# A change to a kernel

A Trainium2 kernel in Tile for eight cores. Each change is traced through the code before it is run; then its result is given, and at the end why.

## The inputs

From the reference program:

~~~python
D_MODEL = 1024
BATCH = 1
SEQ = 1024
DEPTH = 2
CHUNK = 64
N_META = 16
N_PAD = CHUNK - N_META
N_MIXERS = 2
RMS_EPS = 1e-6
L2_EPS = 1e-6
GDN_QK_HEADS = 8
GDN_V_HEADS = 16
GDN_HEAD_DIM = 128
GDN_CONV = 4
GDN_KEY_DIM = GDN_QK_HEADS * GDN_HEAD_DIM
GDN_VAL_DIM = GDN_V_HEADS * GDN_HEAD_DIM
GDN_QKV_DIM = 2 * GDN_KEY_DIM + GDN_VAL_DIM
GDN_IN = GDN_QKV_DIM + GDN_VAL_DIM + 2 * GDN_V_HEADS
ML_HEADS = 4
ML_QK_DIM = 128
ML_V_DIM = 256
ML_GATE_CAP = 15.0
ML_QK_TOT = ML_HEADS * ML_QK_DIM
ML_V_TOT = ML_HEADS * ML_V_DIM
ML_IN = 2 * ML_QK_TOT + 2 * ML_V_TOT + 2 * ML_HEADS
FFN_DIM = 2816
FFN_CONV = 3
N_GDN_LAYERS = (DEPTH + 1) // 2
N_ML_LAYERS = DEPTH // 2
kernel_name = "hybrid_gdn_mlstm_convffn_trunk"
_drawn_inputs = setup_float32
def setup_float32(seed: int = 0) -> dict:
    key = jax.random.key(0)
    ks = jax.random.split(key, 20)
    f32 = jnp.float32
    nrm = lambda k, shape, s: jax.random.normal(k, shape, f32) * s
    x = nrm(ks[0], (BATCH, SEQ, D_MODEL), 1.0)
    meta_tokens = nrm(ks[1], (N_META, D_MODEL), 1.0)
    norm_w = 1.0 + nrm(ks[2], (DEPTH, 4, D_MODEL), 0.05)
    gdn_w_in = nrm(ks[3], (N_GDN_LAYERS, D_MODEL, GDN_IN), D_MODEL ** -0.5)
    gdn_conv_w = nrm(ks[4], (N_GDN_LAYERS, GDN_CONV, GDN_QKV_DIM), GDN_CONV ** -0.5)
    gdn_a_log = jnp.log(jax.random.uniform(ks[5], (N_GDN_LAYERS, GDN_V_HEADS), f32, 1.0, 16.0))
    dt = jnp.exp(jax.random.uniform(ks[6], (N_GDN_LAYERS, GDN_V_HEADS), f32, np.log(1e-3), np.log(1e-1)))
    gdn_dt_bias = dt + jnp.log(-jnp.expm1(-dt))
    gdn_norm_w = 1.0 + nrm(ks[7], (N_GDN_LAYERS, GDN_HEAD_DIM), 0.05)
    gdn_w_out = nrm(ks[8], (N_GDN_LAYERS, GDN_VAL_DIM, D_MODEL), GDN_VAL_DIM ** -0.5)
    ml_w_in = nrm(ks[9], (N_ML_LAYERS, D_MODEL, ML_IN), D_MODEL ** -0.5)
    ig_b = nrm(ks[10], (N_ML_LAYERS, ML_HEADS), 0.1)
    fg_b = jnp.linspace(3.0, 6.0, ML_HEADS, dtype=f32)[None] + nrm(ks[11], (N_ML_LAYERS, ML_HEADS), 0.1)
    ml_gate_b = jnp.concatenate([ig_b, fg_b], -1)
    ml_norm_w = 1.0 + nrm(ks[12], (N_ML_LAYERS, ML_V_TOT), 0.05)
    ml_w_out = nrm(ks[13], (N_ML_LAYERS, ML_V_TOT, D_MODEL), ML_V_TOT ** -0.5)
    ffn_w_up = nrm(ks[14], (DEPTH, D_MODEL, 2 * FFN_DIM), D_MODEL ** -0.5)
    ffn_conv_w = nrm(ks[15], (DEPTH, FFN_CONV, 2 * FFN_DIM), FFN_CONV ** -0.5)
    ffn_conv_b = nrm(ks[16], (DEPTH, 2 * FFN_DIM), 0.01)
    ffn_w_down = nrm(ks[17], (DEPTH, FFN_DIM, D_MODEL), FFN_DIM ** -0.5)
    return {"x": x, "meta_tokens": meta_tokens, "norm_w": norm_w,
            "gdn_w_in": gdn_w_in, "gdn_conv_w": gdn_conv_w, "gdn_a_log": gdn_a_log,
            "gdn_dt_bias": gdn_dt_bias, "gdn_norm_w": gdn_norm_w, "gdn_w_out": gdn_w_out,
            "ml_w_in": ml_w_in, "ml_gate_b": ml_gate_b, "ml_norm_w": ml_norm_w, "ml_w_out": ml_w_out,
            "ffn_w_up": ffn_w_up, "ffn_conv_w": ffn_conv_w, "ffn_conv_b": ffn_conv_b, "ffn_w_down": ffn_w_down}
def setup_float32(seed=0):
    import zlib
    import numpy as np
    out = dict(_drawn_inputs(seed))
    spreads = {}
    factors = {'ffn_conv_b': 4.202}
    for name, (base, spread) in spreads.items():
        noise = np.random.default_rng([zlib.crc32(name.encode()), seed]).standard_normal(out[name].shape)
        drawn = base * np.exp(spread * noise) if base else spread * noise
        out[name] = __import__('jax').numpy.asarray(drawn.astype(out[name].dtype))
    for name, factor in factors.items():
        out[name] = (out[name] * factor).astype(out[name].dtype)
    return out
def setup_inputs():
    return {k: jnp.asarray(v).astype(jnp.bfloat16) for k, v in setup_float32(0).items()}
~~~

## The kernel

This version passes the check below. Parts that the changes do not touch are left out, as marked.

~~~python
import math
import concourse.bass as bass
from concourse import mybir
F32 = mybir.dt.float32
BF = mybir.dt.bfloat16
AF = mybir.ActivationFunctionType
OP = mybir.AluOpType
D = 1024
NM = 16
EPS = 1e-6
HALF = 512
FF = 352
def input_shard_spec():
    return {}
def kernel(tc, ins, outs):
    nc = tc.nc
    out = outs[0]
    G = [list(range(8))]
    pid = nc.partition_id()
    V, S, P, T, Q = nc.vector, nc.scalar, nc.gpsimd, nc.tensor, nc.sync
    from contextlib import ExitStack
    es = ExitStack()
# ... lines 23 to 29 left out
    def nosync(a, b):
        tc.add_manual_dep(a.ins, b.ins.name, mybir.DependencyInfo(mybir.DependencyClass.NoSync, mybir.DependencyReason.DATA), reason="act table order")
    def pin():
        i = S.preload_act_table_set("natural_log_exp_and_others")
        if last_silu[0] is not None:
            nosync(i, last_silu[0])
        pin_ins[0] = i
    def act(o, i, f, **kw):
        r = S.activation(o, i, f, **kw)
        if f == AF.Silu:
            if last_lnexp[0] is not None:
                nosync(r, last_lnexp[0])
            last_silu[0] = r
        elif f in (AF.Ln, AF.Exp):
            if pin_ins[0] is not None:
                nosync(r, pin_ins[0])
            last_lnexp[0] = r
        return r
    def mm_ps(dt=F32, n=512):
        return psm.tile([128, n], dt, name="mm", tag="mm", bufs=4)
    def sm_ps():
        return psm.tile([128, 512], F32, name="sm", tag="sm", bufs=1)
    def acc_ps(i):
        return psm.tile([128, 512], F32, name=f"acc{i}", tag=f"acc{i}", bufs=1)
    def gt_ps(dt=F32, n=512):
        return psm.tile([128, n], dt, name="gt", tag="gt", bufs=1)
    def acc_bf(i):
        return psm.tile([128, 1024], BF, name=f"acc{i}", tag=f"acc{i}", bufs=1)
# ... lines 58 to 60 left out
    decA = g1.tile([128, 18, 128], BF, name="decA")
    egA = g1.tile([128, 18, 128], BF, name="egA")
    decB = g1.tile([128, 18, 128], BF, name="decB")
    gtA = g1.tile([128, 18], F32, name="gtA")
    xpool = ExitStack()
    xp = xpool.enter_context(tc.sbuf_pool(name="xp", bufs=1, side="right"))
    xm = xp.tile([16, D], BF, name="xm")
    Q.dma_start(out=xm[:], in_=ins["meta_tokens"][:, :])
    nwr = xp.tile([64, 128], BF, name="nwr")
    xt = []
    for t in range(8):
        a = xp.tile([128, D], BF, name=f"xt{t}", tag="xt", bufs=8)
# ... lines 73 to 76 left out
    win = xp.tile([128, 8, 516], BF, name="win")
    hslot = wp.tile([128, 16, D], BF, name="hslot", tag="wout")
# ... lines 79 to 82 left out
    def wsl(ap2, c0, n):
        return ap2[:, bass.ds(c0, n)].rearrange("(k p) c -> p k c", p=128)
    gall = xp.tile([128, 8, 32], BF, name="gall")
# ... lines 86 to 88 left out
    cwr = xp.tile([4, 512], BF, name="cwr")
# ... lines 90 to 93 left out
    alb = xp.tile([128, 16], BF, name="alb")
    dtb = xp.tile([128, 16], BF, name="dtb")
# ... lines 96 to 99 left out
    gnr = xp.tile([2, 128], BF, name="gnr")
    Q.dma_start(out=gnr[0:1, :], in_=ins["gdn_norm_w"][0:1, :])
    Q.dma_start(out=gnr[1:2, :], in_=ins["ml_norm_w"][0:1, bass.ds(pid * 128, 128)])
    xo = xp.tile([128, D], BF, name="xo")
    Q.dma_start(out=xo[0:64, :], in_=x2[bass.ds(pid * 64, 64), :])
    Q.dma_start(out=xo[64:128, :], in_=x2[bass.ds(pid * 64 + 512, 64), :])
    mo = xp.tile([2, D], BF, name="mo")
    Q.dma_start(out=mo[:], in_=ins["meta_tokens"][bass.ds(pid * 2, 2), :])
    fr = []
    for i in range(2):
        a = xp.tile([4, 704], BF, name=f"fr{i}")
# ... lines 111 to 114 left out
    def load_up(i, gt_=None):
        w = wp.tile([128, 8, 704], BF, name=f"wup{i}", tag="wup")
        u = ins["ffn_w_up"][i]
        if gt_:
            gt_(w[0:1, 7, 0:2])
            gt_(w[0:1, 7, 702:704])
        Q.dma_start(out=w[:, :, 0:FF], in_=wsl(u, pid * FF, FF))
        Q.dma_start(out=w[:, :, FF:704], in_=wsl(u, pid * FF + 2816, FF))
        return w
    JS = [(0, 128), (128, 128), (256, 96)]
    def load_down(i, gt_=None):
        u = ins["ffn_w_down"][i].rearrange("(s c) d -> c s d", c=FF)
        ws = []
        for j, (c0, n) in enumerate(JS):
            w = wdpool.tile([128, 8, D], BF, name=f"wd{i}{j}", tag=f"wd{j}")
            for h in range(2):
                if gt_:
                    gt_(w[0:1, 4 * h, 0:2], 2 * j + h)
                Q.dma_start(out=w[0:n, 4 * h:4 * h + 4, :], in_=u[c0:c0 + n, 4 * h:4 * h + 4, :])
            ws.append(w)
        return ws
    wup0 = load_up(0)
    mlw = ins["ml_w_in"][0]
    hd = pid // 2
    mall = cst.tile([128, 8, 8], BF, name="mall")
    Q.dma_start(out=mall[:], in_=mlw[:, 3072:3080].rearrange("(k p) c -> p k c", p=128))
    mgb = cst.tile([128, 8], BF, name="mgb")
    Q.dma_start(out=mgb[:], in_=ins["ml_gate_b"][0].partition_broadcast(128))
    pin()
    ident = cst.tile([128, 128], BF, name="ident")
    identf = cst.tile([128, 128], F32, name="identf")
    triU = cst.tile([128, 128], F32, name="triU")
    strL = cst.tile([128, 128], F32, name="strL")
    strLb = cst.tile([128, 128], BF, name="strLb")
    triUb = cst.tile([128, 128], BF, name="triUb")
    blk = cst.tile([128, 4, 32], BF, name="blk")
    lmc = cst.tile([128, 5, 32], BF, name="lmc")
    x2m = cst.tile([128, 32], BF, name="x2m")
    mneg = cst.tile([128, 4, 128], BF, name="mneg")
    mnegf = cst.tile([128, 128], F32, name="mnegf")
    ones = cst.tile([128, 128], BF, name="ones")
    onesf = cst.tile([128, 128], F32, name="onesf")
    vmask = cst.tile([128, 9], F32, name="vmask")
    eps_t = cst.tile([128, 1], F32, name="eps_t")
    qsc_t = cst.tile([128, 1], F32, name="qsc_t")
# ... lines 160 to 163 left out
    def sel(ap, pattern, base, cm, op, fill):
        P.affine_select(out=ap, in_=ap, compare_op=op, fill=fill, base=base, pattern=pattern, channel_multiplier=cm)
# ... lines 166 to 177 left out
    def nw(i, n, k):
        return nwc[:, (i * 4 + n) * 8 + k:(i * 4 + n) * 8 + k + 1]
    gbt = cst.tile([128, 2], F32, name="gbt")
    def prep_ml(after):
        Q.dma_start(out=mwin[:, :, 0:128], in_=wsl(mlw, hd * 128, 128))
        Q.dma_start(out=mwin[:, :, 128:256], in_=wsl(mlw, hd * 128 + 512, 128))
        Q.dma_start(out=mwin[:, :, 256:384], in_=wsl(mlw, pid * 128 + 1024, 128))
        Q.dma_start(out=mwin[:, :, 384:512], in_=wsl(mlw, pid * 128 + 2048, 128))
        P.tensor_copy(wmg[:, :, 0:1], mall[:, :, bass.ds(hd, 1)])
        P.tensor_copy(wmg[:, :, 32:33], mall[:, :, bass.ds(hd + 4, 1)])
        P.tensor_copy(gbt[:, 0:1], mgb[:, bass.ds(hd, 1)])
        P.tensor_copy(gbt[:, 1:2], mgb[:, bass.ds(hd + 4, 1)])
        for k in range(8):
            nosync(V.tensor_scalar(out=mwin[:, k, :], in0=mwin[:, k, :], scalar1=nw(1, 0, k), scalar2=None, op0=OP.mult), after)
            V.tensor_scalar(out=wmg[:, k, :], in0=wmg[:, k, :], scalar1=nw(1, 0, k), scalar2=None, op0=OP.mult)
    def fold_up(w, i, after=None):
        for k in range(8):
            r = V.tensor_scalar(out=w[:, k, :], in0=w[:, k, :], scalar1=nw(i, 2, k), scalar2=None, op0=OP.mult)
            if after is not None:
                nosync(r, after)
    def rsqrt_act(dst, src, n_mean, bias2=0.0, tmp=None):
        p = src.shape[0]
        tmp = src if tmp is None else tmp
        act(tmp, src, AF.Ln, bias=eps_t[0:p, :], scale=1.0 / n_mean)
        act(dst, tmp, AF.Exp, bias=bias2, scale=-0.5)
    nwc = cst.tile([128, 64], F32, name="nwc")
# ... lines 204 to 206 left out
    ssx = cst.tile([128, 9], F32, name="ssx")
    rsx = cst.tile([128, 9], F32, name="rsx")
    V.memset(ssx[:], 1.0)
    tlist = [(xm, 16, 0)] + [(xt[t], 128, t + 1) for t in range(8)]
    for grp in ([0, 1, 2], [3, 4], [5, 6], [7, 8]):
        for ti in grp:
            a, p, c = tlist[ti]
            junk = xp.tile([128, D], BF, name="junk", tag="junk", bufs=2)
# ... lines 215 to 220 left out
        for ti in grp:
            a, p, c = tlist[ti]
            xn = xp.tile([128, D], BF, name="xn", tag="xn", bufs=2)
# ... lines 224 to 238 left out
    colw = cst.tile([128, 18], F32, name="colw")
# ... lines 240 to 246 left out
    for i in range(2):
        c = cst.tile([128, 6, 4], F32, name=f"fcw{i}")
# ... lines 249 to 257 left out
    NA, NB = 66, 64
    hsA = res.tile([128, 8, NA], F32, name="hsA")
    hsB = res.tile([128, 8, NB], F32, name="hsB")
# ... lines 261 to 273 left out
    GRP = [(0, 16), (16, 512), (528, 512)]
    def proj_mm(ps, c0, M, col, n):
        for k in range(8):
            T.matmul(ps[0:M, 0:n], win[:, k, c0:c0 + M], hT[:, k, col:col + n], start=(k == 0), stop=(k == 7))
    dg = xp.tile([128, 16, 128], BF, name="dg")
    for i in range(16):
        P.tensor_scalar(out=dg[:, i, :], in0=ident[:], scalar1=colw[:, i:i + 1], scalar2=None, op0=OP.mult)
    kq = g1.tile([128, 9, 2, 128], BF, name="kq")
    vT = g1.tile([128, 9, 2, 128], BF, name="vT")
    V.memset(kq[:, 0, :, :], 0.0)
    V.memset(vT[:, 0, :, :], 0.0)
    zs = g1.tile([128, 2, 1040], BF, name="zs")
# ... lines 286 to 288 left out
    def grid(t, sl, gi):
        if gi == 0:
            return t[:, 0, sl, 0:16]
        return t[:, 1 + 4 * (gi - 1):5 + 4 * (gi - 1), sl, :]
    sil = xp.tile([128, 2, 1040], BF, name="sil")
    def proj_raw(ct):
        raws[ct] = xp.tile([128, 1043], BF, name="raw", tag="raw", bufs=3)
        V.memset(raws[ct][:, 0:3], 0.0)
        for gi, (c0, n) in enumerate(GRP):
            ps = mm_ps()
            proj_mm(ps, 128 * ct, 128, c0, n)
            if ct == 3:
                S.copy(raws[ct][:, 3 + c0:3 + c0 + n], ps[:, 0:n])
            else:
                V.tensor_copy(raws[ct][:, 3 + c0:3 + c0 + n], ps[:, 0:n])
    def conv_silu(ct):
        for gi, (c0, n) in enumerate(GRP):
            ps = mm_ps()
            for tap in range(4):
                T.matmul(ps[:, 0:n], dg[:, 4 * ct + tap, :], raws[ct][:, c0 + tap:c0 + tap + n], start=(tap == 0), stop=(tap == 3))
            if ct < 2:
                act(sil[:, ct, c0:c0 + n], ps[:, 0:n], AF.Silu)
            else:
                pv = ps[:, 0:n] if gi == 0 else ps[:].rearrange("p (c t) -> p c t", c=4)
                act(grid(vT, ct - 2, gi), pv, AF.Silu)
# ... lines 314 to 316 left out
        c0, n = (0, 16) if c == 0 else (16 + 128 * (c - 1), 128)
        for k in range(8):
            T.matmul(gpv[0:n, c, :], hT[:, k, c0:c0 + n], win[:, k, 512:516], start=(k == 0), stop=(k == 7))
    gsb = g1.tile([128, 9, 4], F32, name="gsb")
# ... lines 321 to 324 left out
    beta = g1.tile([128, 9, 2], F32, name="beta")
    nbeta = g1.tile([128, 9, 2], F32, name="nbeta")
    gcol = g1.tile([128, 9, 2], F32, name="gcol")
    gt1 = g1.tile([128, 9, 2], F32, name="gt1")
    gt2 = g1.tile([128, 9, 2], F32, name="gt2")
    alv = g1.tile([128, 2], F32, name="alv")
    dtv = g1.tile([128, 2], F32, name="dtv")
# ... lines 332 to 351 left out
    ghl = g1.tile([128, 2, 18], F32, name="ghl")
    ghb = g1.tile([128, 18], BF, name="ghb")
# ... lines 354 to 356 left out
    eg = g1.tile([128, 36], F32, name="eg")
    act(eg[:], ps[:, 0:36], AF.Exp)
    bexp = g1.tile([128, 18], F32, name="bexp")
# ... lines 360 to 363 left out
    gtri = xp.tile([128, 2, 18, 128], BF, name="gtri")
# ... lines 365 to 367 left out
    for i in range(0, 18, 4):
        nm = min(4, 18 - i)
        W = 128 * nm
# ... lines 371 to 381 left out
    def dec_t():
        for i0 in (0, 8, 16):
            pst = mm_ps(BF, 1024)
            for i in range(i0, min(i0 + 8, 18)):
                T.transpose(pst[:, 128 * (i - i0):128 * (i - i0) + 128], decA[:, i, :], ident[:])
            for i in range(i0, min(i0 + 8, 18)):
                V.scalar_tensor_tensor(out=decB[:, i, :], in0=pst[:, 128 * (i - i0):128 * (i - i0) + 128], scalar=nbf[:, i:i + 1], in1=strLb[:], op0=OP.mult, op1=OP.mult)
# ... lines 389 to 396 left out
    for gi, (c0, n) in enumerate(GRP):
        for ct in (1, 0):
            sq = g1.tile([128, 512], BF, name="sq", tag="sq", bufs=2)
# ... lines 400 to 402 left out
            rb = g1.tile([128, 512], BF, name="rb", tag="rb", bufs=2)
# ... lines 404 to 415 left out
    for s in (1, 2, 4, 8, 16):
        m = xp.tile([128, 128], BF, name=f"lm{s}")
# ... lines 418 to 434 left out
    def z_proj():
        for gi, (c0, n) in enumerate(GRP):
            for h in range(2):
                ps = sm_ps()
                for k in range(8):
                    T.matmul(ps[:, 0:n], winz[:, k, 128 * h:128 * h + 128], hT[:, k, c0:c0 + n], start=(k == 0), stop=(k == 7))
                S.copy(zs[:, h, c0:c0 + n], ps[:, 0:n])
                yield
    xpool.close()
    rA = res.tile([128, 8, 2, NA], BF, name="rA")
    rB = res.tile([128, 8, 2, NB], BF, name="rB")
    oA = [res.tile([128, 8, NA], BF, name=f"oA{h}") for h in range(2)]
    oB = [res.tile([128, 8, NB], BF, name=f"oB{h}") for h in range(2)]
    oraw = g1.tile([128, 2, 1040], BF, name="oraw")
    St = [None]
    def a2a(dst, src):
        with tc.collective(replica_groups=G, shared_outs=[d for d in dst], sems=len(dst)) as cc:
            incs = []
            for i, (d, s) in enumerate(zip(dst, src)):
                incs.append(cc.remote_dma_broadcast_einops(d, s, remote_sem=cc.sems[i], rearrange="R p S f -> S p R f"))
            for i, d in enumerate(dst):
                cc.wait_inc(cc.sems[i], incs[i], acquire=[d])
    def bc(ap, shape):
        return ap.to_broadcast(shape)
    YB = {}
    yc = [0]
    def y_tiles(g2):
        for s_ in (32, 64):
            YB[s_] = [g2.tile([128, 4, 128], BF, name=f"Y{s_}_{b}") for b in range(3)]
            for t_ in YB[s_]:
                for m in range(4):
                    P.tensor_copy(t_[:, m, :], ident[:])
    def chunk_prep(cs, g2, pst_f, E_=V):
# ... lines 468 to 470 left out
        W = nm * 128
        kta = g2.tile([128, 4, 256], BF, name="kta", tag="kta", bufs=4)
        uw = g2.tile([128, 4, 256], BF, name="uw", tag="uw", bufs=4)
        PQ = g2.tile([128, 4, 256], BF, name="PQ", tag="PQ", bufs=4)
# ... lines 475 to 485 left out
        Nn = g2.tile([128, 4, 128], BF, name="Nn", tag="Nn", bufs=3)
# ... lines 487 to 493 left out
        def t4(name, bufs):
            return g2.tile([128, 4, 128], BF, name=name, tag=name, bufs=bufs)
        def tc_(name, bufs):
            return g2.tile([128, 4, 32], BF, name=name, tag=name, bufs=bufs)
        def expand(o, c):
            V.tensor_tensor(out=o[:, 0:nm].rearrange("p m (b t) -> p m b t", b=4), in0=bc(c[:, 0:nm].unsqueeze(2), [128, nm, 4, 32]),
                            in1=bc(blk[:].unsqueeze(1), [128, nm, 4, 32]), op=OP.mult)
        def mv(p, w):
            return p[:, 0:nm * w].rearrange("p (m t) -> p m t", t=w)
# ... lines 503 to 520 left out
        def scl(i):
            if i >= nm:
                return
            kp = pst[:, 128 * (i // 2):128 * (i // 2) + 128]
            vp = pst[:, 256 + 128 * i:384 + 128 * i]
            S.mul(rhsb[:, i, 128:256], kp, bexp[:, m0 + i:m0 + i + 1])
            S.mul(rhsb[:, i, 0:128], vp, betaf[:, m0 + i:m0 + i + 1])
            V.tensor_scalar(out=kta[:, i, 0:128], in0=kp, scalar1=eg[:, 18 + m0 + i:19 + m0 + i], scalar2=None, op0=OP.mult)
# ... lines 529 to 549 left out
        for s in (32, 64):
            Y = YB[s][yi]
# ... lines 552 to 594 left out
    CH = {}
    def scan(cs, ps_st, ps_o):
        for c in cs:
            kta, uw, PQ, m = CH[c]
            if c < 8:
                ps = ps_st()
                for h in range(2):
                    sl = slice(128 * h, 128 * h + 128)
                    if c > 0:
                        T.matmul(ps[:, sl], PQ[:, m + h, 0:128], St[c][:, h, :], start=True, stop=False)
                    T.matmul(ps[:, sl], kta[:, m + h, 0:128], uw[:, m + h, 0:128], start=(c == 0), stop=True)
                Sn = g1.tile([128, 2, 128], BF, name="Sn", tag="Sn", bufs=3)
                S.copy(Sn[:].rearrange("p h t -> p (h t)"), ps[:, 0:256])
                St.append(Sn)
            w = 16 if c == 0 else 128
            ps = ps_o()
            for h in range(2):
                o = ps[:, w * h:w * h + w]
                if c > 0:
                    T.matmul(o, St[c][:, h, :], PQ[:, m + h, 128:256], start=True, stop=False)
                T.matmul(o, uw[:, m + h, 0:128], kta[:, m + h, 128:128 + w], start=(c == 0), stop=True)
            k0 = 0 if c == 0 else 16 + 128 * (c - 1)
            S.copy(oraw[:, :, k0:k0 + w], ps[:, 0:2 * w].rearrange("p (h t) -> p h t", h=2))
            yield
    def run(gens):
        gens = list(gens)
        while gens:
            for g in list(gens):
                if next(g, StopIteration) is StopIteration:
                    gens.remove(g)
    def o_norm(h, col, n):
        src = oraw[:, h, col:col + n]
        sq = g1.tile([128, 512], BF, name="sq", tag="sq", bufs=2)
        V.tensor_mul(sq[:, 0:n], src, src)
        p2 = mm_ps()
        T.matmul(p2[:, 0:n], ones[:], sq[:, 0:n], start=True, stop=True)
        z = zs[:, h, col:col + n]
        act(p2[:, 0:n], p2[:, 0:n], AF.Ln, bias=eps_t[:], scale=1.0 / 128.0)
        rb = g1.tile([128, 512], BF, name="rb", tag="rb", bufs=2)
        act(rb[:, 0:n], p2[:, 0:n], AF.Exp, scale=-0.5)
        ob = g1.tile([128, 512], BF, name="ob", tag="ob", bufs=1)
        V.tensor_mul(ob[:, 0:n], src, rb[:, 0:n])
        return ob, z
    def gdn_out(half):
        for h in range(2):
            ob, z = o_norm(h, 16 + 512 * half, 512)
            dst = (oA if half == 0 else oB)[h]
            V.tensor_mul(dst[:, :, 0:64], ob[:].rearrange("p (s f) -> p s f", s=8), z.rearrange("p (s f) -> p s f", s=8))
            if half == 0:
                ob, z = o_norm(h, 0, 16)
                V.tensor_mul(dst[:, :, 64:66], ob[:, 0:16].rearrange("p (s f) -> p s f", s=8), z.rearrange("p (s f) -> p s f", s=8))
        r = rA if half == 0 else rB
        a2a([r[:, :, h, :] for h in range(2)], [(oA if half == 0 else oB)[h][:] for h in range(2)])
# ... lines 648 to 651 left out
    hgA = wlate.tile([128, 8, 8, NA], BF, name="hgA")
    hgB = wlate.tile([128, 8, 8, NB], BF, name="hgB")
    HS = [hsA, hsB]
    NT = [NA, NB]
    HG = [hgA, hgB]
    hn = [res.tile([128, 8, NT[i]], BF, name=f"hn{i}") for i in range(2)]
    def sumsq(src, n, tag):
        sq = res.tile([128, 8, NA], BF, name="sqr", tag="sqr", bufs=2)
        if isinstance(src, list):
            for i, s in enumerate(src):
                act(sq[:, 4 * i:4 * i + 4, 0:n], s, AF.Square)
        else:
            act(sq[:, :, 0:n], src, AF.Square)
        p = sm_ps()
        for k in range(8):
            T.matmul(p[:, 0:n], ones[:], sq[:, k, 0:n], start=(k == 0), stop=(k == 7))
        r = res.tile([128, NA], F32, name="rsv", tag="rsv", bufs=4)
        rsqrt_act(r[:, 0:n], p[:, 0:n], D)
        return r
    def mix_tail(half, accs, li, ni, last=False, late_ag=False):
        n = NT[half]
        av = [a[:, 0:4 * n].rearrange("p (k t) -> p k t", k=4) for a in accs]
        tmp = res.tile([128, 8, NA], F32, name="mtmp", tag="mtmp", bufs=1)
        hs = HS[half]
        w0 = (li * 4 + ni) * 8
        for i in range(2):
            V.tensor_tensor(out=tmp[:, 4 * i:4 * i + 4, 0:n], in0=av[i], in1=bc(nwc[:, w0 + 4 * i:w0 + 4 * i + 4].unsqueeze(2), [128, 4, n]), op=OP.mult)
        r1 = sumsq(av, n, "a")
        V.tensor_tensor(out=tmp[:, :, 0:n], in0=tmp[:, :, 0:n], in1=bc(r1[:, 0:n].unsqueeze(1), [128, 8, n]), op=OP.mult)
        if last:
            V.tensor_add(hn[half][:], hs[:], tmp[:, :, 0:n])
            return
        V.tensor_add(hs[:], hs[:], tmp[:, :, 0:n])
        r2 = sumsq(hs[:], n, "b")
        hni = V.tensor_tensor(out=hn[half][:], in0=hs[:], in1=bc(r2[:, 0:n].unsqueeze(1), [128, 8, n]), op=OP.mult)
        if late_ag:
            return hni
        ag(half)
    def ag(half):
        hg = HG[half]
        with tc.collective(replica_groups=G, shared_outs=[hg[:]], sems=1) as cc:
            inc = cc.remote_dma_broadcast_einops(hg[:].rearrange("p r k t -> p r (k t)"), hn[half][:].rearrange("p k t -> p (k t)"), remote_sem=cc.sems[0], repeat="R p f -> S p R f")
            cc.wait_inc(cc.sems[0], inc, acquire=[hg[:]])
    def hview(half, k):
        return HG[half][:, :, k, 0:64]
    def hmeta(k):
        return hgA[:, :, k, 64:66]
    def ffn(li, wup, last):
        fs = ExitStack()
        f1 = fs.enter_context(tc.sbuf_pool(name=f"f{li}", bufs=1, reuse_waits="tile"))
        ra = [[f1.tile([128, 8, NT[half]], BF, name=f"ra{half}{j}") for j in range(3)] for half in range(2)]
        us = []
        for t in range(6):
            u = f1.tile([128, 1042], BF, name=f"u{t}")
            V.memset(u[:, 0:2], 0.0)
            us.append(u)
        actv = [[f1.tile([128, 8, NT[half]], BF, name=f"act{half}{j}") for j in range(3)] for half in range(2)]
        cw = fcw[li]
        def up(half):
            for j, (c0, M) in enumerate(JS):
                for u in range(2):
# ... lines 713 to 715 left out
                    for k in range(8):
                        T.matmul(ps[0:M, :], wup[:, k, cs:cs + M], hview(half, k), start=(k == 0), stop=(k == 7))
                    S.copy(us[t][0:M, 18 + 512 * half:530 + 512 * half], ps[0:M, :])
                    if half == 0:
                        ps = mm_ps()
                        for k in range(8):
                            T.matmul(ps[0:M, 0:16], wup[:, k, cs:cs + M], hmeta(k), start=(k == 0), stop=(k == 7))
                        S.copy(us[t][0:M, 2:18], ps[0:M, 0:16])
                lo, n = (0, 528) if half == 0 else (528, 512)
                cv = []
                for u in range(2):
                    t = 3 * u + j
                    w = lambda a: cw[0:M, t, a:a + 1]
                    us_ = us[t]
                    c1 = f1.tile([128, 528], F32, name="c1", tag="c1", bufs=3)
                    c2 = c1
                    c3 = f1.tile([128, 528], BF, name="c3", tag="c3", bufs=3)
                    act(c1[0:M, 0:n], us_[0:M, lo:lo + n], AF.Identity, scale=w(0), bias=w(3))
                    V.scalar_tensor_tensor(out=c2[0:M, 0:n], in0=us_[0:M, lo + 1:lo + 1 + n], scalar=w(1), in1=c1[0:M, 0:n], op0=OP.mult, op1=OP.add)
                    V.scalar_tensor_tensor(out=c3[0:M, 0:n], in0=us_[0:M, lo + 2:lo + 2 + n], scalar=w(2), in1=c2[0:M, 0:n], op0=OP.mult, op1=OP.add)
                    cv.append(c3)
                sg = f1.tile([128, 528], BF, name="sg", tag="sg", bufs=1)
                eg_ = f1.tile([128, 528], F32, name="eg_", tag="c1", bufs=3)
# ... lines 739 to 745 left out
                if half == 0:
                    V.tensor_mul(a[0:M, :, 64:66], sg[0:M, 0:16].rearrange("p (s f) -> p s f", s=8), cv[1][0:M, 0:16].rearrange("p (s f) -> p s f", s=8))
                a2a([ra[half][j][0:M]], [a[0:M]])
                yield
        def down(half, wd):
            n = NT[half]
            accs = [acc_ps(0), acc_ps(1)] if half == 0 else [gt_ps(), mm_ps()]
            for j, (c0, M) in enumerate(JS):
                for dt in range(8):
                    o = accs[dt // 4][:, (dt % 4) * n:(dt % 4) * n + n]
                    for s in range(8):
                        T.matmul(o, wd[j][0:M, s, 128 * dt:128 * dt + 128], ra[half][j][0:M, s, :],
                                 start=(j == 0 and s == 0 and dt % 4 == 0), stop=(j == 2 and s == 7 and dt % 4 == 3), skip_group_check=True)
            return mix_tail(half, accs, li, 3, last, late_ag=True)
        return up, down, fs, ra
    def gdn_a():
        yield from scan(range(5), lambda: acc_ps(0), lambda: acc_ps(1))
        gdn_out(0)
        yield
    def out_proj(half):
        n = NT[half]
        r = (rA, rB)[half]
        accs = [acc_ps(0), acc_ps(1)]
        for dt in range(8):
            o = accs[dt // 4][:, (dt % 4) * n:(dt % 4) * n + n]
            for kt in range(16):
                T.matmul(o, wout[:, kt, 128 * dt:128 * dt + 128], r[:, kt // 2, kt % 2, :], start=(kt == 0), stop=(kt == 15))
        return accs
    y_tiles(g2)
    run([chunk_prep([0, 1], g2, lambda: acc_bf(0), P), chunk_prep([2, 3], g2, lambda: acc_bf(1), P), chunk_prep([4], g2, lambda: gt_ps(BF, 1024), P)])
    run([z_proj()])
    for h in range(2):
        for c0, n in GRP:
            z = zs[:, h, c0:c0 + n]
            e = g1.tile([128, 512], F32, name="ze", tag="ze", bufs=1)
            act(e[:, 0:n], z, AF.Exp, scale=-1.0)
            act(e[:, 0:n], e[:, 0:n], AF.Ln, bias=1.0)
            sgz = g1.tile([128, 512], BF, name="ob", tag="ob", bufs=1)
            act(sgz[:, 0:n], e[:, 0:n], AF.Exp, scale=-1.0)
            V.scalar_tensor_tensor(out=z, in0=z, scalar=gnw, in1=sgz[:, 0:n], op0=OP.mult, op1=OP.mult)
    wout = wp.tile([128, 16, D], BF, name="wout", tag="wout")
    wo = ins["gdn_w_out"][0].rearrange("(k p) d -> p k d", p=128)
    for i in range(4):
        Q.dma_start(out=wout[:, 4 * i:4 * i + 4, :], in_=wo[:, 4 * i:4 * i + 4, :])
    fold_up(wup0, 0)
    run([gdn_a(), chunk_prep([5, 6], g2, lambda: gt_ps(BF, 1024)), chunk_prep([7, 8], g2, lambda: mm_ps(BF, 1024))])
    up0, down0, fs0, ra0 = ffn(0, wup0, False)
    run([scan(range(5, 9), mm_ps, mm_ps)])
    oacc = out_proj(0)
    gdn_out(1)
    mix_tail(0, oacc, 0, 1)
    mix_tail(1, out_proj(1), 0, 1)
    g2p.close()
    gp.close()
    mwp = ExitStack()
    mwpool = mwp.enter_context(tc.sbuf_pool(name="mwp", bufs=1, side="right", reuse_waits="tile"))
    mwin = mwpool.tile([128, 8, 512], BF, name="mwin")
    wmg = mwpool.tile([128, 8, 33], BF, name="wmg")
    V.memset(wmg[:], 0.0)
    wdp = ExitStack()
    wdpool = wdp.enter_context(tc.sbuf_pool(name="wdp", bufs=1, side="right", reuse_waits="tile"))
    def dgate(ap, src):
        Q.dma_start(out=ap, in_=src)
    def gate(ap):
        dgate(ap, hgB[0:1, 7, 7, 62:64])
    wd0 = load_down(0, lambda ap, i: dgate(ap, hgA[0:1, 7, 7, 62:64]) if i < 2 else gate(ap))
    run([up0(0)])
    mixa = down0(0, wd0)
    ub = up0(1)
    run([ub])
    ag(0)
    for q in range(4):
        dgate(mwin[0:1, 7, 128 * q:128 * q + 2], ra0[0][2][0:1, 7, 62:64])
    prep_ml(mixa)
    gps_ = ExitStack()
    mgp = gps_.enter_context(tc.sbuf_pool(name="mgp", bufs=1, side="right", reuse_waits="tile"))
    Rd = mgp.tile([128, 8, 128], F32, name="Rd")
    fl = mgp.tile([128, 1040], F32, name="fl")
    Rb = mgp.tile([128, 1040], F32, name="Rb")
    lrow = mgp.tile([1, 2, 529], F32, name="lrow")
    erow = mgp.tile([1, 2, 529], F32, name="erow")
    bb = mgp.tile([1, 528], F32, name="bb")
    mrow = mgp.tile([1, 528], F32, name="mrow")
    gb2 = mgp.tile([1, 2], F32, name="gb2")
    zr = mgp.tile([1, 1], F32, name="zr")
    c15 = mgp.tile([1, 1], F32, name="c15")
    Rd0 = mgp.tile([16, 16], F32, name="Rd0")
    cjc = mgp.tile([128, 9], F32, name="cjc")
    pad = mgp.tile([1, 1], F32, name="pad")
# ... lines 835 to 837 left out
    def ml_gates(half, banks):
        bi = [0]
        def nb():
            bi[0] += 1
            return banks[(bi[0] - 1) % len(banks)]()
        c1 = 1 if half == 0 else 5
        m0 = 16 if half == 0 else 0
        n = 512 + m0
        ne = n + (1 if half == 0 else 0)
        p = nb()
        for k in range(8):
            T.matmul(p[0:33, :], wmg[:, k, :], hview(half, k), start=(k == 0), stop=(k == 7))
        for g in range(2):
            act(erow[:, g, m0:n], p[32 * g:32 * g + 1, :], AF.Exp, scale=2.0 / 15.0, bias=gb2[:, g:g + 1])
        if half == 0:
            p = nb()
            for k in range(8):
                T.matmul(p[0:33, 0:16], wmg[:, k, :], hmeta(k), start=(k == 0), stop=(k == 7))
            for g in range(2):
                act(erow[:, g, 0:16], p[32 * g:32 * g + 1, 0:16], AF.Exp, scale=2.0 / 15.0, bias=gb2[:, g:g + 1])
                act(erow[:, g, 528:529], zr[:], AF.Exp, bias=gb2[:, g:g + 1])
        er = erow[:, :, 0:ne]
        act(er, er, AF.Ln, bias=1.0)
        act(er, er, AF.Exp, scale=-1.0)
        V.tensor_scalar(out=lrow[:, 0, 0:ne], in0=erow[:, 0, 0:ne], scalar1=-30.0, scalar2=15.0, op0=OP.mult, op1=OP.add)
        ef = erow[:, 1, 0:ne]
        act(ef, ef, AF.Exp, scale=30.0, bias=c15[:])
        act(ef, ef, AF.Ln, bias=1.0)
        V.tensor_scalar(out=lrow[:, 1, 0:ne], in0=ef, scalar1=-1.0, scalar2=None, op0=OP.mult)
        li, lf = lrow[:, 0, 0:n], lrow[:, 1, 0:n]
        b_, m_ = bb[:, 0:n], mrow[:, 0:n]
        if half == 0:
            V.scalar_tensor_tensor(out=pad[:], in0=lrow[:, 1, 528:529], scalar=48.0, in1=lrow[:, 0, 528:529], op0=OP.mult, op1=OP.max)
        V.tensor_tensor_scan(out=m_, data0=lf, data1=li, initial=(pad[:] if half == 0 else mrow[:, 527:528]), op0=OP.add, op1=OP.max)
        V.tensor_tensor_scan(out=b_, data0=lf, data1=zr[:].to_broadcast([1, n]), initial=(0.0 if half == 0 else bb[:, 527:528]), op0=OP.add, op1=OP.add)
        V.tensor_sub(lf, b_, m_)
        V.tensor_sub(li, li, b_)
        g0 = 16 + 512 * half
        p = nb()
        T.matmul(p[:, :], onesf[0:1, :], lf[:, m0:n], start=True, stop=True)
        S.copy(Rb[:, g0:g0 + 512], p[:, :])
        if half == 0:
            p = nb()
            T.matmul(p[:, 0:16], onesf[0:1, :], lf[:, 0:16], start=True, stop=True)
            T.matmul(p[:, 16:32], onesf[0:1, :], m_[:, 0:16], start=True, stop=True)
            T.matmul(p[0:16, 32:33], li[:, 0:16], onesf[0:1, 0:1], start=True, stop=True)
            S.copy(Rb[:, 0:16], p[:, 0:16])
            act(fl[:, 0:16], p[:, 16:32], AF.Exp, scale=-1.0)
            V.tensor_copy(cjc[0:16, 0:1], p[0:16, 32:33])
            V.tensor_tensor(out=Rd0[:], in0=Rb[0:16, 0:16], in1=mnegf[0:16, 0:16], op=OP.add)
        p = nb()
        for i in range(4):
            T.matmul(p[:, i:i + 1], li[:, m0 + 128 * i:m0 + 128 * i + 128], onesf[0:1, 0:1], start=True, stop=True)
        V.tensor_copy(cjc[:, c1:c1 + 4], p[:, 0:4])
        rdi = V.tensor_tensor(out=Rd[:, 4 * half:4 * half + 4, :], in0=Rb[:, g0:g0 + 512].rearrange("p (c t) -> p c t", c=4), in1=bc(mnegf[:].unsqueeze(1), [128, 4, 128]), op=OP.add)
        p = nb()
        T.matmul(p[:, :], onesf[0:1, :], m_[:, m0:n], start=True, stop=True)
        act(fl[:, g0:g0 + 512], p[:, :], AF.Exp, scale=-1.0)
        return rdi
    wup1 = load_up(1, lambda ap: dgate(ap, hgA[0:1, 7, 7, 62:64]))
    down0(1, wd0)
    ml_gates(0, [lambda: acc_ps(0), lambda: acc_ps(1)])
    ag(1)
    fs0.close()
    mwo = wp.tile([128, 8, D], BF, name="mwo", tag="wout")
    for i in range(2):
        gate(mwo[0:1, 4 * i + 3, D - 2:D])
        Q.dma_start(out=mwo[:, 4 * i:4 * i + 4, :], in_=ins["ml_w_out"][0].rearrange("(k p) d -> p k d", p=128)[:, 4 * i:4 * i + 4, :])
    wd1 = load_down(1, lambda ap, j: gate(ap))
    ms = ExitStack()
    m1 = ms.enter_context(tc.sbuf_pool(name="m1", bufs=1, reuse_waits="tile"))
    qk = m1.tile([128, 2, 1040], BF, name="qk")
    og = m1.tile([128, 1040], BF, name="og")
    vt = m1.tile([128, 9, 128], BF, name="vt")
    vch = m1.tile([128, 1040], BF, name="vch")
    def ml_proj(gi, ct):
        c0, n = GRP[gi]
        ps = mm_ps()
        for k in range(8):
            rhs = hmeta(k) if gi == 0 else hview(gi - 1, k)
            T.matmul(ps[:, 0:n], mwin[:, k, 128 * ct:128 * ct + 128], rhs, start=(k == 0), stop=(k == 7))
        if ct == 0:
            S.mul(qk[:, 0, c0:c0 + n], ps[:, 0:n], 128.0 ** -0.5)
        elif ct == 1:
            S.copy(qk[:, 1, c0:c0 + n], ps[:, 0:n])
        elif ct == 2:
            S.copy(vch[:, c0:c0 + n], ps[:, 0:n])
        else:
            e = m1.tile([128, 512], F32, name="oe", tag="oe", bufs=1)
            V.tensor_scalar(out=e[:, 0:n], in0=ps[:, 0:n], scalar1=-40.0, scalar2=None, op0=OP.max)
            act(e[:, 0:n], e[:, 0:n], AF.Exp, scale=-1.0)
            act(e[:, 0:n], e[:, 0:n], AF.Ln, bias=1.0)
            act(og[:, c0:c0 + n], e[:, 0:n], AF.Exp, scale=-1.0)
            V.tensor_scalar(out=og[:, c0:c0 + n], in0=og[:, c0:c0 + n], scalar1=mnw, scalar2=None, op0=OP.mult)
    def ml_vt(grp):
        ps = mm_ps(BF, 1024)
        for i, c in enumerate(grp):
            k0, n = (0, 16) if c == 0 else (16 + 128 * (c - 1), 128)
            T.transpose(ps[0:n, 128 * i:128 * i + 128], vch[:, k0:k0 + n], ident[:])
            S.copy(vt[0:n, c, :], ps[0:n, 128 * i:128 * i + 128])
    mh = [m1.tile([128, 8, NT[i]], BF, name=f"mh{i}") for i in range(2)]
    mg = [m1.tile([128, 8, NT[i]], BF, name=f"mg{i}") for i in range(2)]
    rh = [m1.tile([128, 8, NT[i]], BF, name=f"rh{i}") for i in range(2)]
    rg = [m1.tile([128, 8, NT[i]], BF, name=f"rg{i}") for i in range(2)]
    def attend(units, n, q0, num, den):
        for ui, (j, st, dia) in enumerate(units):
# ... lines 944 to 948 left out
            E = m1.tile([128, 512], BF, name="E", tag="E", bufs=3)
# ... lines 950 to 955 left out
            wD = m1.tile([128, 512], BF, name="wD", tag="wD", bufs=3)
# ... lines 957 to 960 left out
    def finish_h(n, q0, num, den, dst):
        dab = m1.tile([128, 512], F32, name="dab", tag="dab", bufs=1)
        act(dab[:, 0:n], den[:, 0:n], AF.Abs)
        V.tensor_tensor(out=dab[:, 0:n], in0=dab[:, 0:n], in1=fl[:, q0:q0 + n], op=OP.max)
        act(dab[:, 0:n], dab[:, 0:n], AF.Ln)
        act(dab[:, 0:n], dab[:, 0:n], AF.Exp, scale=-1.0)
        V.tensor_tensor(out=dst, in0=num[:, 0:n].rearrange("p (s f) -> p s f", s=8), in1=dab[:, 0:n].rearrange("p (s f) -> p s f", s=8), op=OP.mult)
    def ml_meta():
        V.tensor_copy(mg[0][:, :, 64:66], og[:, 0:16].rearrange("p (s f) -> p s f", s=8))
        pm = gt_ps()
        attend([(0, 0, Rd0[:])], 16, 0, pm[:, 0:16], pm[:, 16:32])
        finish_h(16, 0, pm[:, 0:16], pm[:, 16:32], mh[0][:, :, 64:66])
    def ml_att(half):
        q0 = 16 + 512 * half
        V.tensor_copy(mg[half][:, :, 0:64], og[:, q0:q0 + 512].rearrange("p (s f) -> p s f", s=8))
        num, den = acc_ps(0), acc_ps(1)
        units = [(0, 0, None)]
        for j in range(1, 5 + 4 * half):
            if j <= 4 * half:
                units.append((j, 0, None))
            else:
                units.append((j, 128 * (j - 1 - 4 * half), Rd[:, j - 1, :]))
        attend(units, 512, q0, num, den)
        finish_h(512, q0, num, den, mh[half][:, :, 0:64])
        a2a([rh[half][:], rg[half][:]], [mh[half][:], mg[half][:]])
    def ml_out(half):
        n = NT[half]
        sq = res.tile([128, 8, NA], BF, name="sqr", tag="sqr", bufs=2)
        act(sq[:, :, 0:n], rh[half][:], AF.Square)
        p = sm_ps()
        for h in range(4):
            for e in range(2):
                T.matmul(p[:, n * h:n * h + n], ones[:], sq[:, 2 * h + e, 0:n], start=(e == 0), stop=(e == 1))
        rs = m1.tile([128, 4, NA], F32, name="rs4", tag="rs4", bufs=2)
        rsf = rs[:].rearrange("p h t -> p (h t)")[:, 0:4 * n]
        rsqrt_act(rsf, p[:, 0:4 * n], 256.0, tmp=rsf)
        xg = rh[half]
        V.tensor_mul(xg[:], rh[half][:], rg[half][:])
        xr = m1.tile([128, 8, NA], BF, name="xr", tag="xr", bufs=2)
        V.tensor_tensor(out=xr[:, :, 0:n].rearrange("p (h e) t -> p h e t", e=2), in0=xg[:, :, 0:n].rearrange("p (h e) t -> p h e t", e=2),
                        in1=bc(rsf.rearrange("p (h t) -> p h t", h=4).unsqueeze(2), [128, 4, 2, n]), op=OP.mult)
        accs = [gt_ps(), mm_ps()]
        for dt in range(8):
            o = accs[dt // 4][:, (dt % 4) * n:(dt % 4) * n + n]
            for kt in range(8):
                T.matmul(o, mwo[:, kt, 128 * dt:128 * dt + 128], xr[:, kt, 0:n], start=(kt == 0), stop=(kt == 7))
        mix_tail(half, accs, 1, 1)
    for ct in (2, 0, 1, 3):
        for gi in (0, 1):
            ml_proj(gi, ct)
    ml_vt((0, 1, 2, 3, 4))
    ml_meta()
    g1i = ml_gates(1, [gt_ps, sm_ps])
    ml_att(0)
    for ct in (2, 0, 1, 3):
        ml_proj(2, ct)
    ml_vt((5, 6, 7, 8))
    ml_out(0)
    ml_att(1)
    fold_up(wup1, 1, g1i)
    ml_out(1)
    gps_.close()
    ms.close()
    up1, down1, fs1, ra1 = ffn(1, wup1, True)
    fps = ExitStack()
    finp = fps.enter_context(tc.sbuf_pool(name="finp", bufs=1, reuse_waits="tile"))
    def fin_out(half):
        fg = finp.tile([128, 8, HALF], BF, name=f"fg{half}")
        fin = finp.tile([128, HALF], BF, name=f"fin{half}")
        ps = mm_ps(BF, 1024)
        for k in range(8):
            e = k // 4
            T.transpose(ps[64 * e:64 * e + 64, 128 * (k % 4):128 * (k % 4) + 128], hn[half][:, k, 0:64], ident[:])
        S.copy(fin[:], ps[:, 0:512])
        with tc.collective(replica_groups=G, shared_outs=[fg[:]], sems=1) as cc:
            inc = cc.remote_dma_broadcast_einops(fg[:], fin[:], remote_sem=cc.sems[0], repeat="R p f -> S p R f")
            cc.wait_inc(cc.sems[0], inc, acquire=[fg[:]])
        for e in range(2):
            Q.dma_start(out=out[0, 512 * half:512 * half + 512, 512 * e:512 * e + 512].rearrange("(r p) d -> p r d", p=64), in_=fg[64 * e:64 * e + 64])
    run([up1(0)])
    down1(0, wd1)
    ub = up1(1)
    next(ub)
    next(ub)
    fin_out(0)
    run([ub])
    down1(1, wd1)
    fin_out(1)
    fps.close()
    fs1.close()
    wdp.close()
    mwp.close()
# ... lines 1053 to 1055 left out
~~~

## The check

Each version is built for the chip and then run in the instruction-level simulator with its race detector on. The run must end, and the outputs must be finite and agree with the reference within bounds. A version can fail by a data race, a semaphore race, a deadlock, NaN or inf, wrong values, a read of memory that it has not written, or a refusal by the build. The simulator fills memory that was never written with NaN and refuses most reads of bytes that still belong to an earlier tile. Tile gives a tile its slot at its first write; tiles of one tag take their slots in the order in which the code first writes them, while other ready work may be reordered; a deadlock over slots is found when the kernel is built. The race detector takes semaphore waits and drains, with what follows from them, as order. Queue order serves between TensorE's matmuls and transposes, except in the row-tile case below; on another engine it does not order a compute instruction's write after an earlier compute instruction's read, whatever the distance. It also counts as data races, when nothing orders them, two engines on one PSUM bank and 32-partition quadrant, reads included; two matmuls from different row tiles of one tiling mode into one bank and quadrant; and two Pool instructions in which different Q7 cores both read or both write the same 16 partitions, the cores being counted from each operand's start partition. A wait on an engine's compute instruction covers its earlier compute instructions. Most reads of SBUF or PSUM bytes last written under another tensor's name are refused, padding included.

## Change 1, to the kernel above

~~~diff
--- before.py
+++ after.py
@@ -655,7 +655,7 @@
     NT = [NA, NB]
     HG = [hgA, hgB]
     hn = [res.tile([128, 8, NT[i]], BF, name=f"hn{i}") for i in range(2)]
-    def sumsq(src, n, tag):
+    def sumsq(src, n, after=None):
         sq = res.tile([128, 8, NA], BF, name="sqr", tag="sqr", bufs=2)
         if isinstance(src, list):
             for i, s in enumerate(src):
@@ -664,11 +664,13 @@
             act(sq[:, :, 0:n], src, AF.Square)
         p = sm_ps()
         for k in range(8):
-            T.matmul(p[:, 0:n], ones[:], sq[:, k, 0:n], start=(k == 0), stop=(k == 7))
+            i = T.matmul(p[:, 0:n], ones[:], sq[:, k, 0:n], start=(k == 0), stop=(k == 7))
+            if after is not None and k == 0:
+                nosync(i, after)
         r = res.tile([128, NA], F32, name="rsv", tag="rsv", bufs=4)
         rsqrt_act(r[:, 0:n], p[:, 0:n], D)
         return r
-    def mix_tail(half, accs, li, ni, last=False, late_ag=False):
+    def mix_tail(half, accs, li, ni, last=False, late_ag=False, mid=None):
         n = NT[half]
         av = [a[:, 0:4 * n].rearrange("p (k t) -> p k t", k=4) for a in accs]
         tmp = res.tile([128, 8, NA], F32, name="mtmp", tag="mtmp", bufs=1)
@@ -676,13 +678,13 @@
         w0 = (li * 4 + ni) * 8
         for i in range(2):
             V.tensor_tensor(out=tmp[:, 4 * i:4 * i + 4, 0:n], in0=av[i], in1=bc(nwc[:, w0 + 4 * i:w0 + 4 * i + 4].unsqueeze(2), [128, 4, n]), op=OP.mult)
-        r1 = sumsq(av, n, "a")
+        r1 = sumsq(av, n)
         V.tensor_tensor(out=tmp[:, :, 0:n], in0=tmp[:, :, 0:n], in1=bc(r1[:, 0:n].unsqueeze(1), [128, 8, n]), op=OP.mult)
         if last:
             V.tensor_add(hn[half][:], hs[:], tmp[:, :, 0:n])
             return
         V.tensor_add(hs[:], hs[:], tmp[:, :, 0:n])
-        r2 = sumsq(hs[:], n, "b")
+        r2 = sumsq(hs[:], n, mid() if mid else None)
         hni = V.tensor_tensor(out=hn[half][:], in0=hs[:], in1=bc(r2[:, 0:n].unsqueeze(1), [128, 8, n]), op=OP.mult)
         if late_ag:
             return hni
@@ -747,17 +749,21 @@
                     V.tensor_mul(a[0:M, :, 64:66], sg[0:M, 0:16].rearrange("p (s f) -> p s f", s=8), cv[1][0:M, 0:16].rearrange("p (s f) -> p s f", s=8))
                 a2a([ra[half][j][0:M]], [a[0:M]])
                 yield
-        def down(half, wd):
+        def down_mm(half, wd, js, accs=None):
             n = NT[half]
-            accs = [acc_ps(0), acc_ps(1)] if half == 0 else [gt_ps(), mm_ps()]
-            for j, (c0, M) in enumerate(JS):
+            accs = accs or [acc_ps(0), acc_ps(1)] if half == 0 else [gt_ps(), mm_ps()]
+            for j in js:
+                M = JS[j][1]
                 for dt in range(8):
                     o = accs[dt // 4][:, (dt % 4) * n:(dt % 4) * n + n]
                     for s in range(8):
-                        T.matmul(o, wd[j][0:M, s, 128 * dt:128 * dt + 128], ra[half][j][0:M, s, :],
+                        i = T.matmul(o, wd[j][0:M, s, 128 * dt:128 * dt + 128], ra[half][j][0:M, s, :],
                                  start=(j == 0 and s == 0 and dt % 4 == 0), stop=(j == 2 and s == 7 and dt % 4 == 3), skip_group_check=True)
-            return mix_tail(half, accs, li, 3, last, late_ag=True)
-        return up, down, fs, ra
+            return accs, i
+        def down(half, wd, accs=None, js=(0, 1, 2), mid=None):
+            accs, _ = down_mm(half, wd, js, accs)
+            return mix_tail(half, accs, li, 3, last, late_ag=True, mid=mid)
+        return up, down, fs, ra, down_mm
     def gdn_a():
         yield from scan(range(5), lambda: acc_ps(0), lambda: acc_ps(1))
         gdn_out(0)
@@ -789,7 +795,7 @@
         Q.dma_start(out=wout[:, 4 * i:4 * i + 4, :], in_=wo[:, 4 * i:4 * i + 4, :])
     fold_up(wup0, 0)
     run([gdn_a(), chunk_prep([5, 6], g2, lambda: gt_ps(BF, 1024)), chunk_prep([7, 8], g2, lambda: mm_ps(BF, 1024))])
-    up0, down0, fs0, ra0 = ffn(0, wup0, False)
+    up0, down0, fs0, ra0, dmm0 = ffn(0, wup0, False)
     run([scan(range(5, 9), mm_ps, mm_ps)])
     oacc = out_proj(0)
     gdn_out(1)
@@ -810,12 +816,16 @@
         dgate(ap, hgB[0:1, 7, 7, 62:64])
     wd0 = load_down(0, lambda ap, i: dgate(ap, hgA[0:1, 7, 7, 62:64]) if i < 2 else gate(ap))
     run([up0(0)])
-    mixa = down0(0, wd0)
-    ub = up0(1)
-    run([ub])
+    run([up0(1)])
+    accB = []
+    def mid_a():
+        a, i = dmm0(1, wd0, (0,))
+        accB.append(a)
+        return i
+    mixa = down0(0, wd0, mid=mid_a)
     ag(0)
     for q in range(4):
-        dgate(mwin[0:1, 7, 128 * q:128 * q + 2], ra0[0][2][0:1, 7, 62:64])
+        dgate(mwin[0:1, 7, 128 * q:128 * q + 2], ra0[q // 2][2][0:1, 7, 62:64])
     prep_ml(mixa)
     gps_ = ExitStack()
     mgp = gps_.enter_context(tc.sbuf_pool(name="mgp", bufs=1, side="right", reuse_waits="tile"))
@@ -846,16 +856,19 @@
         ne = n + (1 if half == 0 else 0)
         p = nb()
         for k in range(8):
-            T.matmul(p[0:33, :], wmg[:, k, :], hview(half, k), start=(k == 0), stop=(k == 7))
+            i = T.matmul(p[0:33, :], wmg[:, k, :], hview(half, k), start=(k == 0), stop=(k == 7))
         for g in range(2):
             act(erow[:, g, m0:n], p[32 * g:32 * g + 1, :], AF.Exp, scale=2.0 / 15.0, bias=gb2[:, g:g + 1])
+        if half == 1:
+            yield i
         if half == 0:
             p = nb()
             for k in range(8):
-                T.matmul(p[0:33, 0:16], wmg[:, k, :], hmeta(k), start=(k == 0), stop=(k == 7))
+                i = T.matmul(p[0:33, 0:16], wmg[:, k, :], hmeta(k), start=(k == 0), stop=(k == 7))
             for g in range(2):
                 act(erow[:, g, 0:16], p[32 * g:32 * g + 1, 0:16], AF.Exp, scale=2.0 / 15.0, bias=gb2[:, g:g + 1])
                 act(erow[:, g, 528:529], zr[:], AF.Exp, bias=gb2[:, g:g + 1])
+            yield i
         er = erow[:, :, 0:ne]
         act(er, er, AF.Ln, bias=1.0)
         act(er, er, AF.Exp, scale=-1.0)
@@ -893,10 +906,12 @@
         p = nb()
         T.matmul(p[:, :], onesf[0:1, :], m_[:, m0:n], start=True, stop=True)
         act(fl[:, g0:g0 + 512], p[:, :], AF.Exp, scale=-1.0)
-        return rdi
+        yield rdi
     wup1 = load_up(1, lambda ap: dgate(ap, hgA[0:1, 7, 7, 62:64]))
-    down0(1, wd0)
-    ml_gates(0, [lambda: acc_ps(0), lambda: acc_ps(1)])
+    ga = ml_gates(0, [lambda: acc_ps(0), lambda: acc_ps(1)])
+    down0(1, wd0, accB[0], (1, 2), mid=lambda: next(ga))
+    for _ in ga:
+        pass
     ag(1)
     fs0.close()
     mwo = wp.tile([128, 8, D], BF, name="mwo", tag="wout")
@@ -1010,7 +1025,7 @@
             ml_proj(gi, ct)
     ml_vt((0, 1, 2, 3, 4))
     ml_meta()
-    g1i = ml_gates(1, [gt_ps, sm_ps])
+    *_, g1i = ml_gates(1, [gt_ps, sm_ps])
     ml_att(0)
     for ct in (2, 0, 1, 3):
         ml_proj(2, ct)
@@ -1021,7 +1036,7 @@
     ml_out(1)
     gps_.close()
     ms.close()
-    up1, down1, fs1, ra1 = ffn(1, wup1, True)
+    up1, down1, fs1, ra1, dmm1 = ffn(1, wup1, True)
     fps = ExitStack()
     finp = fps.enter_context(tc.sbuf_pool(name="finp", bufs=1, reuse_waits="tile"))
     def fin_out(half):
~~~

### Trace

1. The diff in order.
 - `sumsq`: the unused `tag` becomes `after`. The k == 0 ones-matmul into the `sm` bank may get a NoSync edge. No shape changes.
 - `mix_tail`: new `mid` callback, called as an argument of the second `sumsq`.
 - `ffn`: `down` splits into `down_mm(half, wd, js, accs=None)` and a wrapper. This touches PSUM tags `acc0`, `acc1`, `gt` (bufs=1) and `mm` (bufs=4). `ffn` returns five values.
 - Layer 0 call site: `up0(1)` now runs before `down0(0)`. `mid_a` issues `dmm0(1, wd0, (0,))` and stores its accumulators in `accB`.
 - `mwin` gates for q = 2, 3 read `ra0[1][2]` instead of `ra0[0][2]`.
 - `ml_gates` becomes a generator with yields after its first matmuls and at its end.
 - The second down becomes `down0(1, wd0, accB[0], (1, 2), mid=lambda: next(ga))`, and the rest of `ga` is drained after it.
 - `ml_gates(1)` is unpacked with `*_, g1i`, and the layer 1 `ffn` is unpacked into five names.

2. `sumsq` and `mix_tail`. `mid() if mid else None` is evaluated before the body of `sumsq` runs, so the instructions from `mid` are issued before that call's `sm_ps()`. Could the NoSync edge point forward? It runs from the k = 0 matmul of `sumsq` to an instruction already issued by `mid`, on the same TensorE. For `mid_a` that instruction is the last j = 0 matmul of half 1. It needs `ra[1][0]`, whose exchange is in `up0(1)`, and `run([up0(1)])` stands before `down0(0, ...)`. No producer of it depends on the later `sumsq`. The edge is acyclic.

3. Moving `up0(1)` earlier. It reads `hview(1, k)`, that is `hgB`, which the second layer 0 `mix_tail` filled through `ag(1)`. Its lower columns `us[t][:, 16:18+...]` come from `up0(0)`, still earlier. `ag(0)`, which overwrites `hgA`, remains after both. The order of `us` writes between halves is unchanged, and `ra` has separate tiles per half, so a later half does not overwrite `ra[0]`. This closes.

4. The gate source. `ra0[1][2]` is [128, 8, 64], and `[0:1, 7, 62:64]` lies inside it. The exchange `a2a([ra[half][j][0:M]], ...)` with M = 96 writes partition 0 and all 64 columns of slot 7. For q // 2 = 0 the old source is used. Written before read under the same name, and a DMA from SBUF to SBUF is legal.

5. `ml_gates` as a generator. With half = 0 the yields are the meta matmul `i`, then `rdi`. `next(ga)` returns the meta matmul, and `for _ in ga` finishes the body. With half = 1 the yields are the 33-row matmul and `rdi`; `*_, g1i` drains both and leaves `rdi`, which `fold_up(wup1, 1, g1i)` expects. `ga` is created before `down0(1, ...)`, but its body begins only at `next`, with `hgA` already regathered by `ag(0)` and `wmg` scaled by `prep_ml`. Its banks are acc0 and acc1, whose earlier tiles are last read in `mix_tail(0, ...)`, all issued before. No cycle appears there.

6. The accumulators in `down_mm`. The line is
 `accs = accs or [acc_ps(0), acc_ps(1)] if half == 0 else [gt_ps(), mm_ps()]`.
 How does Python group this? The conditional expression binds more loosely than `or`, so it reads `(accs or [acc_ps(0), acc_ps(1)]) if half == 0 else [gt_ps(), mm_ps()]`.
 - half = 0, accs None: acc0 and acc1 as before.
 - half = 1, accs None (`mid_a`, and layer 1's `down1(1, wd1)`): `gt` and `mm`, as before.
 - half = 1, accs = `accB[0]`: the condition is false, so the passed pair is dropped and a fresh `gt` and a fresh `mm` tile are made.
 So the second part does not continue in the tiles that hold the j = 0 sum.

7. Running the loop with numbers. In `mid_a`, js = (0,), M = 128, n = 64. For dt = 0 and dt = 4, s = 0, `start` is true and clears the written-bits of the bank; the other columns find clear bits and overwrite. After 64 matmuls the first `gt` tile (call it g1) holds the j = 0 sum of dt 0 to 3 in columns 0 to 255, and the first `mm` tile (m1) that of dt 4 to 7. `stop` is never true, and nothing ever reads these tiles.
 In the second call js = (1, 2). `start=(j == 0 and ...)` is false for every matmul. The first is j = 1, dt = 0, s = 0 into the new tile g2, with no clear. The last is j = 2, dt = 7, s = 7 with `stop` true. `skip_group_check=True` stands on each of them, so a group check on the missing start is not to be expected.

8. What the new tiles physically contain. `gt` has bufs=1, so g2 has the very bank of g1, which was last written by the j = 0 matmuls. The PSUM page of the Trainium skill states that a matmul without `first_mm` adds where the bit is set and overwrites where clear. The bits of columns 0 to 255 are set, so in the `gt` bank the j = 0 sum survives and the total happens to be right.
 The `mm` tag has four slots. Between m1 and m2 no other `mm_ps()` is issued: the second `sumsq` uses `sm`. m2 is therefore the next tile of the tag. With four slots it would take another slot than m1 if slots rotate; the other three last held up-projection results of `up0(1)`, written by 512-column matmuls, which leave bits set on columns 0 to 511 (96 partitions for j = 2, whose quadrants 0 to 2 are set). There the j = 1 matmuls add onto old projection values, and the j = 0 part, 128 of 352 channels per core, is missing. Should m2 be handed m1's own slot, the sum would be right; the printed lines do not fix this choice.

9. Which check meets it first? The reads in `mix_tail`, `in0=av[i]` and `AF.Square`, touch columns 0 to 255, all written by the matmuls of g2 and m2, so those reads belong to the new tiles. The only access to the earlier tile's bytes is the accumulation itself, through the output operand. Whether the simulator counts that addition as a read of an earlier tile's bytes is not shown; if so, the refusal comes first. Otherwise the values are finite: old contents are ordinary projections, and nothing unwritten is touched after several rounds of `mm` tiles.

10. Does the norm hide the error? The second half's features 512 to 1023 get a wrong `av[1]`, and `r1` is computed over the wrong sum. The residual `hsB` then carries the error into layer 1 and the output for half the tokens. The normalisation rescales the vector but cannot restore its direction.

11. Could it deadlock? g2 waits for the release of g1, whose accessors are the j = 0 matmuls, issued earlier on TensorE and waiting on nothing later. m2 has spare slots. No wait ends at itself. PSUM use stays at 4 + 1 + 2 + 1 = 8 banks. Ordering between the matmuls of m2 and earlier evacuations by `S.copy` comes from the slot wait.

12. Weighing. The dropped accumulator pair is certain from the expression's grouping. It spoils the `mm` half of the second FFN half of layer 0, unless slot choice restores it by luck. The forecast is finite wrong values, with a refusal of the accumulation onto another tile's bytes as the next likeliest outcome.

Verdict before the run: it gives wrong values (chance of passing: 7 in 100).

### Result

The version read memory that it had not written, or went out of bounds.

~~~text
concourse.bass_interp.WorkerFailure: Worker process crashed during simulation: 1 (exit code 1), 2 (exit code 1), 3 (exit code 1), 5 (exit code 1), 6 (exit code 1), 7 (exit code 1), 8 (exit code 1)
Worker 1 raised RuntimeError: Attempt to read data for psum tensor gt_3251 (id: 215) accessed memory that's potentially conflicting with
- gt_3114 (line 55, id: 212)
~~~

## Trying a fix

Steps 6 and 9 found it: the conditional drops `accB[0]` at half = 1, so the second part's fresh `gt_3251` (id 215) accumulates over `gt_3114` (id 212, line 55, in `gt_ps`). A repair must keep the passed pair, `mm` included; grouping the defaults does so.

~~~diff
--- before.py
+++ after.py
@@ -752,5 +752,5 @@
         def down_mm(half, wd, js, accs=None):
             n = NT[half]
-            accs = accs or [acc_ps(0), acc_ps(1)] if half == 0 else [gt_ps(), mm_ps()]
+            accs = accs or ([acc_ps(0), acc_ps(1)] if half == 0 else [gt_ps(), mm_ps()])
             for j in js:
                 M = JS[j][1]
~~~

The j = 1 and 2 matmuls now add into the same `gt` and `mm` tiles as j = 0, whose bits only its own `start` cleared. The new risk is that both tiles live across `ag(0)` and `next(ga)`. Between the two parts only `sm`, `acc0` and `acc1` are requested, so no slot wait closes a cycle, and PSUM stays at eight banks. An ordering fault hidden behind the first refusal is the main remaining doubt; a pass is likely. Chance of passing: 87 in 100.

The patched version passed the check.

The pass confirms that handing on `accB[0]` clears the refusal, and the patch cures the fault and keeps the change's new order of work; nothing was run on a chip. "live across `ag(0)` and `next(ga)`": `mix_tail` reads the pair before it calls `mid`. "only `sm`, `acc0` and `acc1` are requested": the printed lines between the parts request only `sm`, and lines 835 to 837, left out, were guessed at.

## Why change 1 failed

An accumulating matmul reads its output's old value where the written-bit is set. The PSUM page of the Trainium skill gives that rule, and the check refuses the read when another tensor's name last wrote the bytes. Before the change one `down` call made the pair and ran j = 0, 1 and 2 in it, so every addition met its own tile.

On a chip the `gt` columns could still sum correctly, by the PSUM page's add-where-set rule. The `mm` tile, in another slot, would lack its j = 0 part and add stale values: harm there, not run, and dependent on the slot chosen.

The trace in hindsight. The ranking in steps 9 and 12 failed. Step 9 left the refusal open: "Whether the simulator counts that addition as a read of an earlier tile's bytes is not shown". The check refuses most reads of bytes last written under another tensor's name, this accumulation's included, and adding needs the old value. With `gt` at `bufs=1` the overlap is certain at the first j = 1 matmul, before any comparison of outputs.

Step 9's "nothing unwritten is touched" answered only the NaN half of that rule. Step 8's account of the `mm` slot rests on rotation, which it rightly left unsettled; it was not needed.

Step 3 names the wrong columns: half 1 starts at `lo` = 528, so what it takes from `up0(0)` is columns 528 and 529 of `us[t]`; its conclusion stands.

To carry over. When an accumulation is split over two calls that pass the PSUM tiles along, check by operator precedence that the second call really gets them; if it gets a new tile that nothing has written yet and its first matmul there has no `start`, that matmul adds wherever the written-bits are set, which reads an earlier tile's bytes and is refused.
